# A change to a kernel

A Trainium2 kernel in raw Bass. Each change is traced through the code before it is run; then its result is given, and at the end why.

## The inputs

From the reference program:

~~~python
D_MODEL = 1024
BATCH = 1
SEQ = 512
DEPTH = 1
CHUNK = 64
POOL_GROUPS = 4
POOL_WINDOWS = (2, 4, 8, 16)
POOL_WIDTH = D_MODEL // 2
POOL_GROUP_DIM = POOL_WIDTH // POOL_GROUPS
SB_HEAD_DIM = 64
SB_HEADS = D_MODEL // 128
SB_WIDTH = SB_HEADS * SB_HEAD_DIM
SB_BLOCK = 128
MEM_LEN = 256
X_HEADS = 4
X_HEAD_DIM = D_MODEL // 16
X_WIDTH = X_HEADS * X_HEAD_DIM
N_BRANCHES = 3
D_FF = -(-8 * D_MODEL // (3 * 256)) * 256
RMS_EPS = 1e-6
IN_WIDTH = POOL_WIDTH + 3 * SB_WIDTH + X_WIDTH + N_BRANCHES * D_MODEL
DEPTH_2 = 2
N_MIXERS = 2
N_HGRN_LAYERS = (DEPTH_2 + 1) // 2
N_MLA_LAYERS = DEPTH_2 // 2
HGRN_EXPAND = 128
HGRN_HEADS = D_MODEL // HGRN_EXPAND
HGRN_VDIM = D_MODEL // HGRN_HEADS
HGRN_CHUNK = 64
MLA_HEADS = D_MODEL // 128
MLA_NOPE = 128
MLA_ROPE = 64
MLA_QK_HEAD = MLA_NOPE + MLA_ROPE
MLA_V_HEAD = 128
MLA_Q_LORA = D_MODEL // 4
MLA_KV_LORA = D_MODEL // 4
ROPE_THETA = 10000.0
Q_BLOCK = 128
D_FF_2 = 2816
FFN_CONV = 3
_drawn_inputs = setup_inputs
def setup_inputs(seed=0):
    out = dict(first_inputs(seed))
    for name, value in second_inputs(seed + 1).items():
        if name != "x":
            out[name + "_2"] = value
    return out
def setup_inputs(seed=0):
    import zlib
    import numpy as np
    out = dict(_drawn_inputs(seed))
    spreads = {}
    factors = {'pool_scale': 3.601,
     'norm_mem': 8.0,
     'norm_mix_post': 3.002,
     'norm_ffn_pre': 2.834,
     'norm_ffn_post': 4.221,
     'norm_mix_2': 5.392,
     'norm_ffn_2': 4.335,
     'hgrn_out_norm_2': 7.423,
     'mla_q_a_norm_2': 8.0,
     'mla_kv_a_norm_2': 8.0,
     'mla_q_norm_2': 8.0,
     'mla_k_norm_2': 8.0,
     'ffn_conv_b_2': 8.0}
    for name, (base, spread) in spreads.items():
        noise = np.random.default_rng([zlib.crc32(name.encode()), seed]).standard_normal(out[name].shape)
        drawn = base * np.exp(spread * noise) if base else spread * noise
        out[name] = __import__('jax').numpy.asarray(drawn.astype(out[name].dtype))
    for name, factor in factors.items():
        out[name] = (out[name] * factor).astype(out[name].dtype)
    return out
~~~

## The kernel

This version passes the check below. Parts that the changes do not touch are left out, as marked.

~~~python
from contextlib import ExitStack
import numpy as np
import concourse.bass as bass
from concourse import mybir
P = 128
S = 512
D = 1024
KD = D // P
M = 256
FF = 2816
NFF = FF // P
GROUPS = (12, NFF - 12)
# ... lines 13 to 15 left out
TILE = S
# ... lines 17 to 19 left out
SLOTS = 4
WIDE = 3
# ... lines 22 to 47 left out
class Signal:
    def __init__(self, sem):
        self.sem, self.n, self.table, self.counted = sem, 0, {}, False
    def mark(self, *event):
        self.n += 1
        assert self.table.setdefault(event, self.n) == self.n, event
        return self.sem, 1
    def at(self, *event):
        return self.sem, self.table[event] if self.counted else 0
class NoInstruction:
    def then_inc(self, sem, by):
        return self
# ... lines 60 to 68 left out
        self.unit, self.table, self.ahead = 0, None, False
    def wait_ge(self, sem, value):
        if self.real and self.met.get(id(sem), 0) < value:
            self.met[id(sem)] = value
            self.op.wait_ge(sem, value)
# ... lines 74 to 77 left out
class Memory:
    def __init__(self, nc, ctx):
# ... lines 80 to 84 left out
        self.h = sb("residual", KD * TILE)
# ... lines 86 to 92 left out
        self.rstd = sb("rstd", TILE)
        self.rstd2 = self.big[:, 19 * TILE:20 * TILE]
        self.small = sb("small", 64)
        self.g_bank = ctx.enter_context(nc.psum_tensor("ps_gemm", [P, 4 * 512], F32))
        self.a_bank = ctx.enter_context(nc.psum_tensor("ps_attend", [P, 4 * 512], F32))
        self.T = Signal(sem("s_tensor_done"))
        self.A = Signal(sem("s_scalar_done"))
        self.V = Signal(sem("s_vector_done"))
        self.U = Signal(sem("s_weights_used"))
        self.s_hi = sem("s_weights_high")
        self.s_lo = sem("s_weights_low")
        self.s_raw = [sem(f"s_weights_raw{j}") for j in range(SLOTS)]
# ... lines 105 to 110 left out
    def recount(self):
        for signal in (self.T, self.A, self.V, self.U):
# ... lines 113 to 118 left out
    def ab(self, b, w=512, off=0):
        return self.a_bank[:, b * 512 + off:b * 512 + off + w]
    def bank(self, b, w=512):
        return self.gb(b, w) if b < 4 else self.ab(b - 4, w)
    def big_tile(self, k, n=1):
        return self.big[:, k * TILE:(k + n) * TILE]
    def high_tile(self, k):
        return self.bigr[:, k * TILE:(k + 1) * TILE]
    def sq_tile(self, k, width=TILE):
        return self.sq[:, k * TILE:k * TILE + width]
def short_unit(m, u):
    return m.before <= u < m.before + N_SHORT
def high(m, s):
    if s.ahead:
        s.ahead = False
        return
    u = s.unit
    s.unit += 1
    if u >= m.n_units:
        return
    j, w = u % SLOTS, UNIT_S if short_unit(m, u) else UNIT
    s.wait_ge(m.s_raw[j], 16 * (u // SLOTS + 1))
# ... lines 141 to 146 stand in the diff
    t.wait_ge(m.s_lo, u + 1)
    return (u % SLOTS) * UNIT
def products(m, t, out, base, pairs, start=True, stop=True):
    for n, (blk, xh, xl) in enumerate(pairs):
        c = base + blk * P
        t.op.matmul(out, m.wh[:, c:c + P], xh, start=start and n == 0, stop=False, skip_group_check=True)
        t.op.matmul(out, m.wl[:, c:c + P], xh, start=False, stop=False, skip_group_check=True)
        ins = t.op.matmul(out, m.wh[:, c:c + P], xl, start=False, stop=stop and n == len(pairs) - 1,
                          skip_group_check=True)
    return ins
def pe_tile(m, t, event, out, xh, xl, quarters=range(4)):
    base = take_unit(m, t)
    w = TILE
    for q in quarters:
        pairs = [(kb, xh[:, kb * w:(kb + 1) * w], xl[:, kb * w:(kb + 1) * w]) for kb in (2 * q, 2 * q + 1)]
        ins = products(m, t, out, base, pairs, start=q == 0, stop=q == 3)
        if q == 3:
            ins.then_inc(*m.U.mark(*event))
            t.unit += 1
def pe_wide(m, t, kb, events, xh, xl):
    sl = slice(kb * TILE, (kb + 1) * TILE)
    bases = [take_unit(m, t, n) for n in range(WIDE)]
    for b, base in enumerate(bases):
        ins = products(m, t, m.gb(b), base, [(kb, xh[:, sl], xl[:, sl])], start=kb == 0, stop=kb == KD - 1)
        if kb == KD - 1:
            ins.then_inc(*m.U.mark(*events[b]))
    if kb == KD - 1:
        t.unit += WIDE
def pe_sum_over_partitions(m, t, event, out, src):
    t.op.matmul(out, m.col("ones", 0, P), src, start=True, stop=True).then_inc(*m.T.mark(*event))
def act_rstd(m, s, event, out, ps, size):
    s.op.activation(out, ps, ACT.Ln, bias=m.col("eps"), scale=1.0 / size).then_inc(*m.A.mark(*event, "ln"))
    s.wait_ge(*m.A.at(*event, "ln"))
    s.op.activation(out, out, ACT.Exp, scale=-0.5).then_inc(*m.A.mark(*event))
def act_operand(m, s, stage, j, src, hi, gain, width=TILE):
    s.op.activation(hi, src, ACT.Identity, scale=gain).then_inc(*m.A.mark(stage, "high", j))
    act_square(m, s, stage, j, src, width)
def act_square(m, s, stage, j, src, width=TILE):
# ... lines 185 to 189 left out
    s.op.activation(m.sq_tile(j % 2, width), src, ACT.Square).then_inc(*m.A.mark(stage, "square", j))
def dve_operand(m, v, stage, j, src, hi, lo, gain, width=TILE):
    v.wait_ge(*m.A.at(stage, "high", j))
    v.op.scalar_tensor_tensor(out=lo, in0=src, scalar=gain, in1=hi.bitcast(F32), op0=ALU.mult,
                              op1=ALU.subtract).then_inc(*m.V.mark(stage, "low", j))
    dve_square_sum(m, v, stage, j, width)
def dve_square_sum(m, v, stage, j, width=TILE):
# ... lines 197 to 199 left out
    if j > 1:
        v.wait_ge(*m.V.at(stage, "sum", j - 1))
    v.op.tensor_tensor(m.ss[:, 0:width], m.ss[:, 0:width], m.sq_tile(j % 2, width), ALU.add)\
        .then_inc(*m.V.mark(stage, "sum", j))
def residual_tile(m, j):
    sl = slice(j * TILE, (j + 1) * TILE)
    return m.h[:, sl], m.nh[:, sl], m.nl[:, sl]
# ... lines 207 to 222 stand in the diff
    return v.op.scalar_tensor_tensor(out=dst, in0=ps, scalar=scale, in1=m.rstd[:, 0:dst.shape[1]], op0=ALU.mult,
                                     op1=ALU.mult)
def pe_to_tokens(m, t, event, bank, src, blocks):
    for b in range(blocks):
        ins = t.op.transpose(bank[:, b * P:(b + 1) * P], src[:, b * P:(b + 1) * P], m.col("ident", 0, P))
    ins.then_inc(*m.T.mark(*event))
def memory_tiles(m, j):
    mem = m.big[:, 4 * TILE:8 * TILE]
    sl, lo = slice(j * M, (j + 1) * M), slice((KD + j) * M, (KD + j + 1) * M)
    return mem[:, sl], m.bigr[:, sl], m.bigr[:, lo]
def pe_memory(m, t):
    t.wait_ge(m.s_gains, 16)
    for j in range(4):
        base = take_unit(m, t)
        for kb in range(KD):
            _, hi, lo = memory_tiles(m, kb)
            t.wait_ge(*m.V.at("mem", "low", kb))
            ins = products(m, t, m.ab(j // 2, M, (j % 2) * M), base, [(kb, hi, lo)], start=kb == 0 and j % 2 == 0,
                           stop=kb == KD - 1)
        ins.then_inc(*m.U.mark("mem", j))
        t.unit += 1
    t.wait_ge(*m.V.at("mem", "sum", KD - 1))
    pe_sum_over_partitions(m, t, ("mem", "total"), m.ab(3, M), m.ss[:, 0:M])
def act_memory(m, s):
# ... lines 247 to 249 left out
    for j in range(KD):
        src, hi, _ = memory_tiles(m, j)
        act_operand(m, s, "mem", j, src, hi, m.col("g_mem", j), M)
        if j in (1, 3, 5):
            high(m, s)
    for _ in range(4):
        high(m, s)
    s.wait_ge(*m.T.at("mem", "total"))
    act_rstd(m, s, ("mem", "rstd"), m.rstd2[:, 0:M], m.ab(3, M), D)
def dve_memory(m, v):
    v.wait_ge(m.s_gains, 16)
    v.wait_ge(m.s_mem, 16)
    for j in range(KD):
        src, hi, lo = memory_tiles(m, j)
        dve_operand(m, v, "mem", j, src, hi, lo, m.col("g_mem", j), M)
def act_input(m, s):
    s.wait_ge(m.s_x, 16)
    for j in range(KD):
        src, hi, _ = residual_tile(m, j)
# ... lines 269 to 273 left out
def dve_input(m, v):
    v.wait_ge(m.s_x, 16)
    for j in range(KD):
        src, hi, lo = residual_tile(m, j)
        dve_operand(m, v, "in", j, src, hi, lo, m.col("g_mix_pre", j))
def dve_memory_values(m, v):
    v.wait_ge(*m.A.at("mem", "rstd"))
    for j in range(4):
        v.wait_ge(*m.U.at("mem", j))
# ... lines 283 to 290 left out
def act_memory_values(m, s):
    for j in range(2):
        s.wait_ge(*m.T.at("mem", "values", j))
        s.op.activation(m.big[:, (4 + j) * M:(5 + j) * M], m.ab(2, M), ACT.Copy).then_inc(*m.A.mark("mem", "values", j))
# ... lines 295 to 299 left out
    for _ in range(g + 1):
        src, dst = dst, (b if dst is a else a)
    return p, a, b, src, dst
def pe_pool(m, t, g):
    bank = pool_bank(g)
    *_, src, _ = pool_tiles(m, g)
    t.wait_ge(*m.V.at("pool", "mixed", g))
    t.op.matmul(m.gb(bank), m.col("w_mix", g * P, P), src, start=True, stop=True).then_inc(*m.T.mark("pool", g))
def act_pool(m, s, g):
# ... lines 309 to 311 left out
    s.op.activation(dst, m.gb(pool_bank(g)), ACT.Identity, scale=m.col("pool_scale", g))\
        .then_inc(*m.A.mark("pool", "scaled", g))
    s.wait_ge(*m.A.at("pool", "scaled", g))
    s.op.activation(m.bigr[:, o:o + TILE], dst, ACT.Copy).then_inc(*m.A.mark("pool", "high", g))
def dve_pool_low(m, v, g):
# ... lines 317 to 319 left out
    v.op.tensor_tensor(m.bigr[:, o + 4 * TILE:o + 5 * TILE], dst, m.bigr[:, o:o + TILE].bitcast(F32), ALU.subtract)\
        .then_inc(*m.V.mark("pool", "low", g))
def dve_pool(m, v, g):
    p, a, b, _, _ = pool_tiles(m, g)
    v.wait_ge(*m.U.at("pool", g))
    if g:
        v.wait_ge(*m.T.at("pool", g - 1))
        v.wait_ge(*m.V.at("pool", "low", g - 1))
# ... lines 328 to 344 left out
def pe_cross(m, t):
# ... lines 346 to 349 left out
    for tb in range(TB):
# ... lines 351 to 357 left out
        if tb < TB - 1:
            bank = pool_bank(tb + 1)
            if bank < 2:
                t.wait_ge(*m.V.at("cross", "q", bank))
# ... lines 362 to 380 left out
    for u in range(2):
        base = take_unit(m, t)
        for k in range(4):
            j = 4 * u + k
            t.wait_ge(*m.V.at("cross", "low", 1))
            t.wait_ge(*(m.A.at("cross", "kept", j - 4) if u else m.A.at("pool", "scaled", (k - 2) % 4)))
            pairs = [(2 * k + kb, m.high_tile(kb), m.high_tile(2 + kb)) for kb in range(2)]
            products(m, t, m.gb(k), base, pairs).then_inc(*(m.T.mark("cross", "kept", j) if k < 3 else
                                                            m.U.mark("cross", "kept", j)))
        t.unit += 1
def act_cross(m, s):
    _, _, _, prob, pt = cross_tiles(m)
# ... lines 393 to 412 left out
        s.op.activation(m.high_tile(j), m.ab(j), ACT.Copy).then_inc(*m.A.mark("cross", "high", j))
# ... lines 414 to 421 left out
def dve_cross(m, v):
    _, _, xq, prob, _ = cross_tiles(m)
# ... lines 424 to 434 left out
        v.op.tensor_scalar(nb, mx, -0.125, None, ALU.mult).then_inc(*m.V.mark("cross", "bias", tb))
# ... lines 436 to 455 left out
def pe_stick(m, t, i):
# ... lines 457 to 464 left out
        for kb in (0, 1, 3, 2):
# ... lines 466 to 468 left out
        for kb in range(TB):
# ... lines 470 to 475 left out
        for kb in range(TB):
# ... lines 477 to 484 left out
        for kb in range(TB):
# ... lines 486 to 510 left out
    base = take_unit(m, t)
    for half in range(2):
# ... lines 513 to 522 left out
        products(m, t, m.gb(2 + half), base, pairs).then_inc(*(m.U if half else m.T).mark("stick", "pooled", i, half))
    t.unit += 1
    values(1)
def act_stick(m, s, i):
    _, _, _, vtok, lg = stick_tiles(m)
# ... lines 528 to 540 left out
    def gates(half):
# ... lines 542 to 547 left out
        s.op.activation(m.sq_tile(half), m.sq_tile(half), ACT.Sigmoid).then_inc(*m.A.mark("stick", "gate2", i, half))
# ... lines 549 to 552 left out
    for _ in range(3):
# ... lines 554 to 557 left out
    s.op.activation(vtok, m.ab(3), ACT.Copy).then_inc(*m.A.mark("stick", "vtok", i))
# ... lines 559 to 568 left out
def dve_stick(m, v, i):
    q, k, vt, _, lg = stick_tiles(m)
# ... lines 571 to 577 left out
    def gates(half):
        v.wait_ge(*m.U.at("stick", "gate0", i, half))
        dve_scaled(m, v, keep[half], m.gb(0)).then_inc(*m.V.mark("stick", "gate0", i, half))
        v.wait_ge(*m.U.at("stick", "gate2", i, half))
        dve_scaled(m, v, m.sq_tile(half), m.gb(1)).then_inc(*m.V.mark("stick", "gate2", i, half))
        v.wait_ge(*m.A.at("stick", "gate2", i, half))
        v.wait_ge(*m.A.at("cross", "kept", 7))
        v.op.tensor_tensor(y(half), y(half), m.sq_tile(half), ALU.mult).then_inc(*m.V.mark("stick", "gated", i, half))
    def pooled(half):
        v.wait_ge(*(m.U if half else m.T).at("stick", "pooled", i, half))
# ... lines 588 to 592 left out
    for n, (name, dst) in enumerate((("q", q), ("k", k), ("v", vt))):
        v.wait_ge(*m.U.at("stick", name, i))
# ... lines 595 to 605 left out
    v.op.tensor_tensor(m.bigr[:, O_LOW + i * TILE:O_LOW + (i + 1) * TILE], m.ab(3),
                       m.bigr[:, O_HIGH + i * TILE:O_HIGH + (i + 1) * TILE].bitcast(F32), ALU.subtract)\
        .then_inc(*m.V.mark("stick", "low", i))
def pe_merge(m, t):
    for j in range(0, KD, 2):
        for n in range(2):
            t.wait_ge(*(m.V.at("merge", "gate", j - 2 + n) if j else m.V.at("stick", "gate0" if n == 0 else "gate2", 3, 1)))
            pe_tile(m, t, ("merge", "gate", j + n), m.gb(n), m.nh, m.nl)
        base = take_unit(m, t)
        t.wait_ge(*m.V.at("stick", "low", 3))
        for n in range(2):
# ... lines 617 to 619 left out
            products(m, t, m.gb(2 + n), base, pairs).then_inc(*(m.U if n else m.T).mark("merge", "out", j + n))
        t.unit += 1
def act_merge(m, s):
    for j in range(0, KD, 2):
        for n in range(2):
            high(m, s)
            s.tables(SIGMOID)
            s.wait_ge(*m.V.at("merge", "gate", j + n))
            s.op.activation(m.sq_tile(n), m.sq_tile(n), ACT.Sigmoid).then_inc(*m.A.mark("merge", "gate", j + n))
        high(m, s)
        for n in range(2):
            s.wait_ge(*m.V.at("merged", "all", j + n))
            s.op.activation(m.high_tile(j + n), m.big_tile(j + n), ACT.Copy).then_inc(*m.A.mark("merge", "high", j + n))
def dve_merge(m, v):
    for j in range(0, KD, 2):
        for n in range(2):
            v.wait_ge(*m.U.at("merge", "gate", j + n))
            if j:
                v.wait_ge(*m.V.at("merged", "all", j - 2 + n))
            dve_scaled(m, v, m.sq_tile(n), m.gb(n)).then_inc(*m.V.mark("merge", "gate", j + n))
        for n in range(2):
            y = m.big_tile(j + n)
            v.wait_ge(*(m.U if n else m.T).at("merge", "out", j + n))
            v.wait_ge(*m.A.at("merge", "gate", j + n))
# ... lines 644 to 647 left out
            v.op.tensor_tensor(y, y, m.sq_tile(n), ALU.add).then_inc(*m.V.mark("merged", "all", j + n))
            v.wait_ge(*m.A.at("merge", "high", j + n))
            v.op.tensor_tensor(m.high_tile(j + n + 8), y, m.high_tile(j + n).bitcast(F32), ALU.subtract)\
                .then_inc(*m.V.mark("merge", "low", j + n))
def pe_project_mix(m, t):
    t.wait_ge(*m.V.at("merge", "low", 7))
    for j in range(KD):
        if j < 4:
            t.wait_ge(*(m.V.at("merge", "gate", 6 + j) if j < 2 else m.V.at("merge", "gated", 4 + j)))
        else:
            t.wait_ge(*m.A.at("mixed", "kept", j - 4))
# ... lines 659 to 661 left out
def act_project_mix(m, s):
    for j in range(KD):
        f = m.big_tile(j)
        high(m, s)
        if j == 0:
            s.wait_ge(*m.V.at("merge", "low", 7))
        s.wait_ge(*m.U.at("mixed", j))
        s.op.activation(f, m.gb(j % 4), ACT.Copy).then_inc(*m.A.mark("mixed", "kept", j))
        s.wait_ge(*m.A.at("mixed", "kept", j))
# ... lines 671 to 673 left out
    act_rstd(m, s, ("mixed", "rstd"), m.rstd2, m.ab(3), D)
# ... lines 675 to 677 left out
def act_post_norm(m, s, stage, gain):
    for j in range(KD):
        src, hi, _ = residual_tile(m, j)
        s.wait_ge(*m.V.at(stage, "residual", j))
        act_operand(m, s, stage, j, src, hi, m.col(gain, j))
def dve_post_norm(m, v, before, stage, post_gain, gain):
    v.wait_ge(*m.A.at(before, "rstd"))
    for j in range(KD):
        f, (h, hi, lo) = m.big_tile(j), residual_tile(m, j)
# ... lines 687 to 689 left out
        v.op.tensor_tensor(h, h, f, ALU.add).then_inc(*m.V.mark(stage, "residual", j))
        if j:
            _, hi, lo = residual_tile(m, j - 1)
            dve_operand(m, v, stage, j - 1, m.h[:, (j - 1) * TILE:j * TILE], hi, lo, m.col(gain, j - 1))
    h, hi, lo = residual_tile(m, KD - 1)
    dve_operand(m, v, stage, KD - 1, h, hi, lo, m.col(gain, KD - 1))
def ffn_first(n, g, idx, half):
# ... lines 697 to 702 stand in the diff
    for g, count in enumerate(GROUPS):
        for idx in range(count):
            for half in range(2):
                b = 2 * (idx % 2) + half
                if ffn_first(n, g, idx, half):
                    continue
                if idx > 1:
                    t.wait_ge(*m.V.at(stage, "scaled", g, idx - 2, half))
                elif g and n == 0:
                    t.wait_ge(*m.A.at(stage, "kept", 0, b))
# ... lines 713 to 782 stand in the diff
            elif n == 0:
                s.wait_ge(*m.V.at(stage, "kept", g, j))
                act_square(m, s, stage + "out", j, m.big_tile(j))
            elif n == 1 and g:
                h, hi, _ = residual_tile(m, j)
                s.wait_ge(*m.V.at("mla", "residual", j))
                act_operand(m, s, "mla", j, h, hi, m.col("g_mix2_1", j))
        tile0 += count
    if n == 0:
        s.wait_ge(*m.T.at("ffn0out", "total"))
        act_rstd(m, s, ("ffn0out", "rstd"), m.rstd2, m.ab(3), D)
def dve_ffn(m, v, n):
    stage = f"ffn{n}"
    v.wait_ge(*m.A.at(stage, "rstd"))
# ... lines 797 to 805 stand in the diff
                    w = lambda tap: m.col(f"conv_w{n - 1}", 44 * tap + c)
                    v.wait_ge(*m.A.at(stage, "tap2", g, idx, half))
                    v.op.scalar_tensor_tensor(out=y[:, 1:S], in0=u[:, 0:S - 1], scalar=w(1), in1=y[:, 1:S], op0=ALU.mult,
                                              op1=ALU.add).then_inc(*m.V.mark(stage, "tap1", g, idx, half))
                    v.wait_ge(*m.V.at(stage, "tap1", g, idx, half))
                    v.op.scalar_tensor_tensor(out=y[:, 2:S], in0=u[:, 0:S - 2], scalar=w(0), in1=y[:, 2:S], op0=ALU.mult,
# ... lines 812 to 821 stand in the diff
            f, (h, _, _) = m.big_tile(j), residual_tile(m, j)
            if n == 0 and g:
                v.wait_ge(*ffn_out(m, stage, g, j))
                v.wait_ge(*m.A.at(stage, "kept", 0, KD - 1))
                v.op.tensor_tensor(f, f, m.bank(j), ALU.add).then_inc(*m.V.mark(stage, "kept", g, j))
                dve_square_sum(m, v, stage + "out", j)
            elif n == 1 and g:
                dve_residual(m, v, "mla", j, m.bank(j), ffn_out(m, stage, g, j), "g_mix2_1")
            elif n:
                v.wait_ge(*ffn_out(m, stage, g, j))
                if g:
                    v.wait_ge(*m.V.at(stage, "residual", 0, KD - 1))
                v.op.tensor_tensor(h, h, m.bank(j), ALU.add).then_inc(*m.V.mark(stage, "residual", g, j))
        tile0 += count
# ... lines 836 to 838 left out
def dve_residual(m, v, stage, j, ps, out, gain):
    h, _, _ = residual_tile(m, j)
    v.wait_ge(*out)
    v.op.tensor_tensor(h, h, ps, ALU.add).then_inc(*m.V.mark(stage, "residual", j))
    for k in ((j - 1,) if j < KD - 1 else (j - 1, j)):
        if k >= 0:
            src, hi, lo = residual_tile(m, k)
            dve_operand(m, v, stage, k, src, hi, lo, m.col(gain, k))
def pe_project_out(m, t, stage, first, rest):
    for j in range(WIDE, KD):
        if j == 3:
            t.wait_ge(*first)
        else:
            t.wait_ge(*m.V.at(stage, "residual", j - 4))
        pe_tile(m, t, (stage, "projected", j), m.gb(j % 4), *rest)
    for j in (4, 5, 6):
        t.wait_ge(*m.V.at(stage, "residual", j))
def act_project_out(m, s, stage, gain):
    for j in range(KD):
        if j >= WIDE:
            high(m, s)
        h, hi, _ = residual_tile(m, j)
        s.wait_ge(*m.V.at(stage, "residual", j))
        act_operand(m, s, stage, j, h, hi, m.col(gain, j))
def dve_project_out(m, v, stage, gain):
    for j in range(KD):
        dve_residual(m, v, stage, j, m.gb(j % 4), m.U.at(stage, "projected", j), gain)
def dve_lower_bounds(m, v):
    lb, e, oml = m.small[:, 16:24], m.small[:, 24:32], m.small[:, 32:40]
    raw = m.col("hgrn_lb", 0, 8)
    v.op.tensor_tensor(e, raw, raw, ALU.subtract).then_inc(*m.V.mark("bounds", "raw"))
# ... lines 870 to 874 left out
    v.op.tensor_tensor(lb, e, e, ALU.subtract).then_inc(*m.V.mark("bounds", "low"))
    v.wait_ge(*m.V.at("bounds", "low"))
# ... lines 877 to 884 left out
        self.key, self.qs, self.cum, self.sg, self.vt, self.vtok, self.diag, self.eg, self.kb, self.tmp, self.o = \
            (t(k) for k in range(11))
        self.xs = [t(11), t(12), t(17)]
        self.cross = m.big[:, 13 * TILE:13 * TILE + 768]
# ... lines 889 to 897 left out
def pe_attend(m, t, i):
    x = Head(m)
    t.wait_ge(*m.A.at("hgrn", "vtok", i))
    t.wait_ge(*m.V.at("hgrn", "kept", i, LAST))
# ... lines 902 to 906 left out
        ins = t.op.matmul(m.ab(3, b - a, (c + 1) * P), x.vtok[:, c * P:(c + 1) * P], x.cross[:, a:b], start=False,
                          stop=c == 2, skip_group_check=True)
# ... lines 909 to 912 left out
def pe_head(m, t, i):
    x = Head(m)
    def pair_scores(left, right, event, bank):
# ... lines 916 to 918 left out
        ins.then_inc(*m.T.mark(*event))
    if i:
        t.wait_ge(*m.V.at("hgrn", "v", i - 1))
        pe_tile(m, t, ("hgrn", "v", i), m.gb(2), m.nh, m.nl)
        pe_attend(m, t, i - 1)
        t.wait_ge(*m.V.at("hgrn", "g", i - 1))
    pe_tile(m, t, ("hgrn", "g", i), m.gb(3), m.nh, m.nl)
    t.wait_ge(*m.V.at("hgrn", "key", i))
    t.wait_ge(*m.A.at("hgrn", "q", i))
    if i:
        t.wait_ge(*m.V.at("hgrn", "kept", i - 1, LAST - 1))
    pair_scores(x.key, x.qs, ("hgrn", "own", i), 0)
    t.wait_ge(*m.V.at("hgrn", "factors", i, 0))
    t.wait_ge(*(m.A.at("hgrn", "o", i - 1) if i else m.A.at("hgrn", "rstd")))
# ... lines 933 to 939 left out
    last = i == KD - 1
    if not last:
        t.wait_ge(*m.V.at("hgrn", "f", i))
        pe_tile(m, t, ("hgrn", "f", i + 1), m.gb(0), m.nh, m.nl)
    else:
        t.wait_ge(*m.V.at("hgrn", "v", i))
        for kb in range(4):
            pe_project_step(m, t, kb)
    for n in range(1, len(LEVELS)):
        t.wait_ge(*m.V.at("hgrn", "factors", i, n))
        t.wait_ge(*(m.V.at("hgrn", "kept", i, n - 2) if n > 1 else m.V.at("hgrn", "kept_own", i)))
# ... lines 951 to 954 left out
            pe_tile(m, t, ("hgrn", "q", i + 1), m.gb(1), m.nh, m.nl, (n - 1,))
# ... lines 956 to 982 left out
def act_attend(m, s, i):
# ... lines 984 to 989 left out
    s.op.activation(x.o, m.ab(3), ACT.Copy).then_inc(*m.A.mark("hgrn", "o", i))
def act_finish(m, s, i):
# ... lines 992 to 998 left out
    s.op.activation(m.high_tile(i), x.o, ACT.Copy).then_inc(*m.A.mark("hgrn", "high_out", i))
def act_head(m, s, i):
# ... lines 1001 to 1009 left out
    s.op.activation(x.qs, x.qs, ACT.Silu).then_inc(*m.A.mark("hgrn", "q", i))
    if i:
        s.wait_ge(*m.V.at("hgrn", "g", i - 1))
        s.op.activation(x.sg, x.sg, ACT.Silu).then_inc(*m.A.mark("hgrn", "g", i - 1))
# ... lines 1014 to 1026 left out
    s.op.activation(x.vtok, m.ab(2), ACT.Copy).then_inc(*m.A.mark("hgrn", "vtok", i))
    last = i == KD - 1
# ... lines 1029 to 1032 left out
    s.op.activation(x.kb, x.kb, ACT.Exp).then_inc(*m.A.mark("hgrn", "to_end", i))
    for n in range(1, len(LEVELS)):
        if n + 2 < len(LEVELS):
            distances(n + 2)
        if n == 1:
            if not last:
                high(m, s)
            s.wait_ge(*m.T.at("hgrn", "cross", i))
# ... lines 1041 to 1047 stand in the diff
    s.tables(SILU)
    s.wait_ge(*m.V.at("hgrn", "g", KD - 1))
    s.op.activation(x.sg, x.sg, ACT.Silu).then_inc(*m.A.mark("hgrn", "g", KD - 1))
    act_attend(m, s, KD - 1)
    act_finish(m, s, KD - 1)
    for _ in range(WIDE):
        high(m, s)
    s.ahead = True
    act_project_out(m, s, "ffn1", "g_ffn2_0")
def dve_finish(m, v, i):
# ... lines 1058 to 1063 left out
    v.op.tensor_tensor(x.o, x.o, x.sg, ALU.mult).then_inc(*m.V.mark("hgrn", "gated", i))
    v.wait_ge(*m.A.at("hgrn", "high_out", i))
    v.op.tensor_tensor(m.high_tile(i + 8), x.o, m.high_tile(i).bitcast(F32), ALU.subtract)\
        .then_inc(*m.V.mark("hgrn", "low_out", i))
def dve_head(m, v, i):
    x = Head(m)
    def distances(n):
# ... lines 1071 to 1075 left out
        elif i:
            v.wait_ge(*m.T.at("hgrn", "pairs", i - 1, LAST - (LAST - n) % 3))
        v.op.tensor_tensor(x0, mid, g0, ALU.subtract)
        v.op.tensor_tensor(x1, g1, mid, ALU.subtract).then_inc(*m.V.mark("hgrn", "distances", i, n))
    def factors(n):
        w = LEVELS[n]
        (x0, x1), (k0, _), (_, q1) = halves(x.xs[n % 3], w), halves(x.key, w), halves(x.qs, w)
        v.wait_ge(*m.A.at("hgrn", "decays", i, n))
        v.op.tensor_tensor(x0, x0, k0, ALU.mult)
        v.op.tensor_tensor(x1, x1, q1, ALU.mult).then_inc(*m.V.mark("hgrn", "factors", i, n))
    def keep_level(n):
# ... lines 1087 to 1090 left out
        v.op.copy_predicated(part(x.diag), mask, part(m.ab(level_bank(n)))).then_inc(*m.V.mark("hgrn", "kept", i, n))
    def wait_only():
        v.op.tensor_copy(m.small[:, 48:49], m.small[:, 16:17])
    v.wait_ge(*m.U.at("hgrn", "f", i))
    dve_scaled(m, v, x.tmp, m.gb(0)).then_inc(*m.V.mark("hgrn", "f", i))
    v.wait_ge(*m.U.at("hgrn", "q", i))
# ... lines 1097 to 1101 left out
    v.op.tensor_scalar(x.key, x.tmp, -1.0, 1.0, ALU.mult, ALU.add).then_inc(*m.V.mark("hgrn", "key", i))
    v.op.tensor_scalar(x.tmp, x.tmp, 2.0 ** -63, None, ALU.max).then_inc(*m.V.mark("hgrn", "forget", i))
# ... lines 1104 to 1109 left out
    v.wait_ge(*m.U.at("hgrn", "v", i))
# ... lines 1111 to 1118 left out
    v.wait_ge(*m.U.at("hgrn", "g", i))
# ... lines 1120 to 1126 left out
    v.op.tensor_tensor(blocks(x.kb), end, blocks(x.cum), ALU.subtract).then_inc(*m.V.mark("hgrn", "to_end", i))
# ... lines 1128 to 1130 left out
    v.op.tensor_tensor(x.kb, x.kb, x.key, ALU.mult).then_inc(*m.V.mark("hgrn", "decayed", i))
# ... lines 1132 to 1135 left out
    for n in range(1, len(LEVELS)):
# ... lines 1137 to 1139 left out
        v.wait_ge(*(m.V.at("hgrn", "kept", i, n - 2) if n > 1 else m.V.at("hgrn", "kept_own", i)))
# ... lines 1141 to 1146 left out
    v.wait_ge(*m.V.at("hgrn", "kept", i, LAST - 1))
    wait_only()
    keep_level(LAST)
def dve_recurrence(m, v):
# ... lines 1151 to 1153 left out
    v.wait_ge(*m.A.at("hgrn", "rstd"))
# ... lines 1155 to 1158 left out
def act_rope(m, s):
    cos, sin, ang = m.big[0:64, 18 * TILE:19 * TILE], m.big[0:64, 19 * TILE:20 * TILE], m.big[0:64, 16 * TILE:17 * TILE]
    s.tables(TRIG)
    s.wait_ge(*m.V.at("rope", "angle"))
    s.op.activation(sin, ang, ACT.Sin)
    s.op.activation(cos, ang, ACT.Sin, scale=0.5).then_inc(*m.A.mark("rope", "half"))
def dve_rope(m, v):
# ... lines 1166 to 1181 left out
    v.op.tensor_scalar(k, k, magic, None, ALU.subtract).then_inc(*m.V.mark("rope", "reduced", 0))
# ... lines 1183 to 1194 left out
class Latent:
    def __init__(self, m):
        t = m.big_tile
        self.kr, self.krsq, self.krot = t(0), t(1), t(2)
        self.qn, self.qr, self.kn, self.krn, self.vt, self.vtok, self.tmp, self.qrr = (t(k) for k in range(3, 11))
        self.rq, self.rk, self.cos, self.sin = m.rstd[:, :], t(11), t(18), t(19)
        self.sqq, self.sqk, self.sqt = m.ss[:, :], m.sq_tile(0), m.sq_tile(1)
        self.probs = [m.big[:, 12 * TILE + o:12 * TILE + o + w] for o, w in ((0, 128), (128, 256), (384, 384), (768, 512))]
        self.pt = m.big[:, 15 * TILE:15 * TILE + ZW]
        self.high = lambda k: m.high_tile(k)
        self.low = lambda k: m.high_tile(4 + k)
def pe_latent(m, t):
    x = Latent(m)
    pe_norm_start(m, t, "mla", [("mla", "in", j) for j in range(WIDE)])
    pe_tile(m, t, ("mla", "in", 3), m.gb(3), m.nh, m.nl)
    t.wait_ge(*m.V.at("mla", "sum_in", 1))
    pe_sum_over_partitions(m, t, ("mla", "total_in", 1), m.ab(3), m.ss[:, :])
    t.wait_ge(*m.V.at("mla", "in", 0))
    pe_tile(m, t, ("mla", "in", 4), m.gb(0), m.nh, m.nl)
    t.wait_ge(*m.V.at("mla", "sum_in", 3))
    pe_sum_over_partitions(m, t, ("mla", "total_in", 3), m.ab(3), m.ss[:, :])
    t.wait_ge(*m.V.at("mla", "kr"))
    t.wait_ge(*m.A.at("mla", "rstd_in", 3))
    t.op.matmul(m.ab(3), m.col("swap", 0, P), x.kr, start=True, stop=True).then_inc(*m.T.mark("mla", "swap_k"))
# ... lines 1219 to 1225 stand in the diff
        dst = m.big_tile(2 + j) if j < 4 else x.kr
        s.wait_ge(*m.V.at("mla", "in", j))
        if j == 4:
            s.op.activation(x.krsq, x.kr, ACT.Square).then_inc(*m.A.mark("mla", "square_in", 4))
            return
        if j == 2:
            s.wait_ge(*m.T.at("mla", "total_in", 1))
        s.op.activation(m.sq_tile(1) if j % 2 else m.ss[:, :], dst, ACT.Square).then_inc(*m.A.mark("mla", "square_in", j))
        if j % 2:
# ... lines 1235 to 1238 left out
            for k in (j - 1, j):
                s.wait_ge(*m.V.at("mla", "normed_in", k))
                s.op.activation(x.high(k), m.big_tile(2 + k), ACT.Copy).then_inc(*m.A.mark("mla", "high_in", k))
def dve_latent(m, v):
    x = Latent(m)
    v.wait_ge(*m.A.at("mla", "rstd"))
    for j in range(5):
        dst = m.big_tile(2 + j) if j < 4 else x.kr
        v.wait_ge(*m.U.at("mla", "in", j))
        dve_scaled(m, v, dst, m.gb(j % 4)).then_inc(*m.V.mark("mla", "in", j))
        if j in (1, 3):
            v.wait_ge(*m.A.at("mla", "square_in", j))
            v.op.tensor_tensor(m.ss[:, :], m.ss[:, :], m.sq_tile(1), ALU.add).then_inc(*m.V.mark("mla", "sum_in", j))
            v.wait_ge(*m.A.at("mla", "rstd_in", j))
            for k in (j - 1, j):
                a = m.big_tile(2 + k)
# ... lines 1255 to 1257 left out
                v.op.tensor_tensor(x.low(k), a, x.high(k).bitcast(F32), ALU.subtract)\
# ... lines 1259 to 1261 left out
    dve_rotate(m, v, x.krot, x.kr, m.ab(3), m.big_tile(3), ("mla", "kr"), m.T.at("mla", "swap_k"), ("mla", "krot"))
def dve_rotate(m, v, dst, src, swapped, tmp, ready, swap, event):
# ... lines 1264 to 1266 left out
    v.op.tensor_tensor(dst[R64, :], src[R64, :], x.cos[R64, :], ALU.mult).then_inc(*m.V.mark(*event, "cos"))
    v.wait_ge(*swap)
    v.op.tensor_tensor(tmp[R64, :], swapped[R64, :], x.sin[R64, :], ALU.mult).then_inc(*m.V.mark(*event, "sin"))
    v.wait_ge(*m.V.at(*event, "sin"))
    v.op.tensor_tensor(dst[R64, :], dst[R64, :], tmp[R64, :], ALU.add).then_inc(*m.V.mark(*event))
def pe_front(m, t, h):
    x = Latent(m)
    for b in range(4):
        base = take_unit(m, t)
# ... lines 1276 to 1283 left out
        products(m, t, m.gb(b), base, [(kb, x.high(blk0 + kb), x.low(blk0 + kb)) for kb in range(2)])\
            .then_inc(*m.U.mark("mla", "front", h, b))
        t.unit += 1
def act_front(m, s, h):
    x = Latent(m)
    for _ in range(4):
        high(m, s)
    s.wait_ge(*m.U.at("mla", "front", h, 1))
# ... lines 1292 to 1296 left out
    s.wait_ge(*m.U.at("mla", "front", h, 2))
# ... lines 1298 to 1302 left out
    s.op.activation(x.qr, m.gb(1), ACT.Copy).then_inc(*m.A.mark("mla", "q", h))
def dve_front(m, v, h):
    x = Latent(m)
    v.wait_ge(*m.A.at("mla", "square_q", h, 1))
    v.op.tensor_tensor(x.sqq, x.sqq, x.sqt, ALU.add).then_inc(*m.V.mark("mla", "sum_q", h))
    v.wait_ge(*m.A.at("mla", "square_k", h))
    v.op.tensor_tensor(x.sqk, x.sqk, x.krsq, ALU.add).then_inc(*m.V.mark("mla", "sum_k", h))
    v.wait_ge(*m.U.at("mla", "front", h, 3))
# ... lines 1311 to 1314 left out
    v.op.tensor_copy(x.vt, m.gb(3)).then_inc(*m.V.mark("mla", "v", h))
# ... lines 1316 to 1348 left out
    v.op.tensor_tensor(x.krn[R64, :], x.krot[R64, :], x.rk[R64, :], ALU.mult).then_inc(*m.V.mark("mla", "k_rope", h))
# ... lines 1350 to 1353 left out
def act_values(m, s, h):
# ... lines 1355 to 1358 left out
    s.op.activation(x.vtok, m.gb(3), ACT.Copy).then_inc(*m.A.mark("mla", "vtok", h))
def pe_scores(m, t, h):
    x = Latent(m)
    t.wait_ge(*m.V.at("mla", "normed", h))
    for qb in range(TB):
        n = (qb + 1) * P
        if h:
            t.wait_ge(*(m.V.at("mla", "kept", h - 1) if qb == 3 else m.A.at("mla", "pt", h - 1)))
# ... lines 1367 to 1387 left out
        v.op.tensor_reduce(mx[:, qb:qb + 1], m.ab(qb, (qb + 1) * P), AX_X, ALU.max).then_inc(*m.V.mark("mla", "max", h, qb))
# ... lines 1389 to 1395 left out
        ins = v.op.tensor_scalar(x.probs[qb], x.probs[qb], sm[:, qb:qb + 1], None, ALU.mult)
# ... lines 1397 to 1401 left out
        for kb in range(qb + 1):
# ... lines 1403 to 1405 left out
def act_probs(m, s, h):
# ... lines 1407 to 1410 left out
    s.op.activation(x.pt, m.ab(0, ZW), ACT.Copy).then_inc(*m.A.mark("mla", "pt", h))
# ... lines 1412 to 1415 left out
    for kb in range(TB):
        w = S - kb * P
        ins = t.op.matmul(m.ab(3, w, kb * P), x.vtok[:, kb * P:(kb + 1) * P], x.pt[:, ZOFF[kb]:ZOFF[kb] + w],
                          start=kb == 0, stop=kb == 3, skip_group_check=True)
    ins.then_inc(*m.T.mark("mla", "out", h))
def act_keep(m, s, h):
    s.wait_ge(*m.T.at("mla", "out", h))
    s.op.activation(m.high_tile(8 + h), m.ab(3), ACT.Copy).then_inc(*m.A.mark("mla", "kept", h))
def dve_keep(m, v, h):
    v.wait_ge(*m.A.at("mla", "kept", h))
    v.op.tensor_tensor(m.high_tile(16 + h), m.ab(3), m.high_tile(8 + h).bitcast(F32), ALU.subtract)\
        .then_inc(*m.V.mark("mla", "kept", h))
def pe_latent_step(m, t, kb):
    t.wait_ge(*m.V.at("mla", "kept", kb))
# ... lines 1430 to 1447 left out
    for kb in range(4):
# ... lines 1449 to 1456 left out
def act_heads(m, s):
# ... lines 1458 to 1471 left out
    for _ in range(WIDE):
        high(m, s)
    s.ahead = True
# ... lines 1475 to 1494 left out
    pe_ffn(m, t, 0)
    pe_post_ffn(m, t)
    pe_recurrence(m, t)
    pe_ffn(m, t, 1)
    pe_latent(m, t)
    pe_heads(m, t)
    pe_ffn(m, t, 2)
# ... lines 1502 to 1508 stand in the diff
        act_stick(m, s, i)
    act_merge(m, s)
    act_project_mix(m, s)
    act_post_norm(m, s, "ffn0", "g_ffn_pre")
    act_ffn(m, s, 0)
    act_post_norm(m, s, "hgrn", "g_mix2_0")
    act_recurrence(m, s)
# ... lines 1516 to 1540 left out
def gpsimd_program(m, g):
    for u in range(m.n_units):
        j, w = u % SLOTS, UNIT_S if short_unit(m, u) else UNIT
        sl = slice(j * UNIT, j * UNIT + w)
        g.wait_ge(m.s_hi, u + 1)
        g.op.tensor_tensor(m.wl[:, sl], m.raw[:, sl], m.wh[:, sl].bitcast(F32), ALU.subtract).then_inc(m.s_lo, 1)
def sync_program(m, q):
    q.op.dma_start(m.par[:, 0:FIRST_COLS], m.dram_par[:, 0:FIRST_COLS]).then_inc(m.s_gains, 16)
    q.op.dma_start(m.big[:, 4 * TILE:8 * TILE], m.dram_memory).then_inc(m.s_mem, 16)
    for u in range(m.n_units):
        j, w = u % SLOTS, UNIT_S if short_unit(m, u) else UNIT
        src, k = unit_source(m, u)
        if u >= SLOTS:
            q.wait_ge(m.s_lo, u - SLOTS + 1)
# ... lines 1555 to 1560 left out
    for j in range(KD):
        sl = slice(j * TILE, (j + 1) * TILE)
        q.wait_ge(*m.V.at("ffn2", "residual", 1, j))
        q.op.dma_start(m.dram_out[:, sl], m.h[:, sl]).then_inc(m.s_out, 16)
    q.wait_ge(m.s_out, 16 * KD)
def weight_units(w):
# ... lines 1567 to 1570 left out
    def ffn(w_in, w_down):
# ... lines 1572 to 1594 left out
    hgrn = w["hgrn_w_in_2"][0]
# ... lines 1596 to 1603 left out
    mla = w["mla_w_in_2"][0]
    full += [tile(mla, j * P) for j in range(4)] + [tile(mla, 4 * P, 64)]
    before = len(full)
# ... lines 1607 to 1658 left out
def build(nc, n_full, before):
    dram = lambda name, shape, dt=F32, kind="ExternalInput": nc.dram_tensor(name, shape, dt, kind=kind).ap()
    with ExitStack() as ctx:
        m = Memory(nc, ctx)
        m.n_units, m.before = n_full + N_SHORT, before
# ... lines 1664 to 1676 left out
        def _(sync):
            sync_program(m, Lane(sync))
        @block.gpsimd
        def _(gpsimd):
            gpsimd_program(m, Lane(gpsimd))
        @block.scalar
        def _(scalar):
            scalar_program(m, Lane(scalar))
        @block.vector
        def _(vector):
            vector_program(m, Lane(vector))
        @block.tensor
        def _(tensor):
# ... lines 1690 to 1694 left out
    full, short, before = weight_units(w)
# ... lines 1696 to 1708 left out
~~~

## The check

Each version is built for the chip and then run in the instruction-level simulator with its race detector on. The run must end, and the outputs must be finite and agree with the reference within bounds. A version can fail by a data race, a semaphore race, a deadlock, NaN or inf, wrong values, a read of memory that it has not written, or a refusal by the build. The simulator fills memory that was never written with NaN and refuses most reads of bytes that still belong to an earlier tile.

## Change 1, to the kernel above

~~~diff
--- before.py
+++ after.py
@@ -141,6 +141,11 @@
     if u >= SLOTS:
         s.wait_ge(m.U.sem, u - SLOTS + 1)
     s.op.activation(m.wh[:, j * UNIT:j * UNIT + w], m.raw[:, j * UNIT:j * UNIT + w], ACT.Copy).then_inc(m.s_hi, 1)
+def unit_of(m, *event):
+    return m.U.table[event] - 1
+def high_to(m, s, u):
+    while s.unit <= min(u, m.n_units - 1):
+        high(m, s)
 def take_unit(m, t, ahead=0):
     u = t.unit + ahead
     t.wait_ge(m.s_hi, u + 1)
@@ -207,16 +212,20 @@
 def pe_norm_start(m, t, stage, events):
     for kb in range(KD):
         t.wait_ge(*m.V.at(stage, "low", kb))
+        if stage == "mla" and kb == 0:
+            t.wait_ge(*m.V.at(stage, "residual", WIDE - 1))
         pe_wide(m, t, kb, events, m.nh, m.nl)
     t.wait_ge(*m.V.at(stage, "sum", KD - 1))
     pe_sum_over_partitions(m, t, (stage, "total"), m.ab(3), m.ss[:, :])
-def act_norm_start(m, s, stage):
-    for _ in range(1 + WIDE):
-        high(m, s)
-    s.ahead = True
+def act_norm_start(m, s, stage, first):
+    first = unit_of(m, *first)
+    high_to(m, s, first + WIDE + 1)
     s.tables(LOGEXP)
     s.wait_ge(*m.T.at(stage, "total"))
     act_rstd(m, s, (stage, "rstd"), m.rstd[:, :], m.ab(3), D)
+    if not stage.startswith("ffn"):
+        high_to(m, s, first + 2 * WIDE)
+        s.ahead = True
 def dve_scaled(m, v, dst, ps, scale=1.0):
     if scale == 1.0:
         return v.op.tensor_tensor(dst, ps, m.rstd[:, 0:dst.shape[1]], ALU.mult)
@@ -697,6 +706,22 @@
     return g == 0 and 2 * idx + half < WIDE
 def ffn_operand(m, idx):
     return m.high_tile(idx), m.high_tile(idx + 12)
+def ffn_y(m, n, idx, half):
+    return m.ab(2 * (idx % 2) + half) if n else m.big_tile(8 + 2 * (idx % 2) + half)
+def ffn_gate(m, idx):
+    return m.big_tile(8 + 2 * (idx % 2))
+def ffn_product(m, n, idx):
+    return ffn_y(m, n, idx, 1) if n else ffn_gate(m, idx)
+def pe_down_bank_free(m, t, n, g, b):
+    stage, count = f"ffn{n}", GROUPS[g]
+    if b < 4:
+        t.wait_ge(*m.V.at(stage, "scaled", g, count - 2 + b // 2, b % 2))
+    elif n:
+        t.wait_ge(*m.V.at(stage, "low", g, count - 2 + (b - 4) // 2))
+    elif g:
+        t.wait_ge(*m.A.at(stage, "kept", 0, b))
+    else:
+        t.wait_ge(*m.A.at(stage, "rstd"))
 def pe_ffn(m, t, n):
     stage = f"ffn{n}"
     pe_norm_start(m, t, stage, [(stage, "up", 0, k // 2, k % 2) for k in range(WIDE)])
@@ -713,70 +738,75 @@
                 elif g:
                     t.wait_ge(*m.V.at(stage, "residual", 0, b))
                 pe_tile(m, t, (stage, "up", g, idx, half), m.gb(b), m.nh, m.nl)
-        for idx in range(count - 2):
+        bases = take_unit(m, t), take_unit(m, t, 1)
+        quads = ((0, 1), (2, 3), (4, 5, 6, 7)) if n else ((4, 5, 6, 7), (0, 1, 2, 3))
+        for quad in quads:
+            for idx in range(2):
+                t.wait_ge(*m.V.at(stage, "low", g, idx))
+                for b in quad:
+                    if idx == 0:
+                        pe_down_bank_free(m, t, n, g, b)
+                    ins = products(m, t, m.bank(b), bases[idx], [(b, *ffn_operand(m, idx))], start=idx == 0, stop=False)
+                if quad == quads[-1]:
+                    ins.then_inc(*m.U.mark(stage, "down", g, idx))
+        t.unit += 2
+        for idx in range(2, count - 2):
             base = take_unit(m, t)
             t.wait_ge(*m.V.at(stage, "low", g, idx))
             for b in range(KD):
-                if idx == 0 and b < 4:
-                    t.wait_ge(*m.V.at(stage, "scaled", g, count - 2 + b // 2, b % 2))
-                elif idx == 0 and g and n == 0:
-                    t.wait_ge(*m.A.at(stage, "kept", 0, b))
-                elif idx == 0 and g:
-                    t.wait_ge(*m.V.at(stage, "residual", 0, b))
-                elif idx == 0:
-                    t.wait_ge(*m.A.at(stage, "rstd"))
-                ins = products(m, t, m.bank(b), base, [(b, *ffn_operand(m, idx))], start=idx == 0, stop=False)
+                ins = products(m, t, m.bank(b), base, [(b, *ffn_operand(m, idx))], start=False, stop=False)
             ins.then_inc(*m.U.mark(stage, "down", g, idx))
             t.unit += 1
         bases = take_unit(m, t), take_unit(m, t, 1)
         t.wait_ge(*m.V.at(stage, "low", g, count - 1))
+        if n:
+            for b in range(KD):
+                ins = products(m, t, m.bank(b), bases[0], [(b, *ffn_operand(m, count - 2))], start=False, stop=False)
+            ins.then_inc(*m.U.mark(stage, "down", g, count - 2))
         for b in range(KD):
-            ins = products(m, t, m.bank(b), bases[0], [(b, *ffn_operand(m, count - 2))], start=False, stop=False)
-            if b == KD - 1:
-                ins.then_inc(*m.U.mark(stage, "down", g, count - 2))
+            if not n:
+                ins = products(m, t, m.bank(b), bases[0], [(b, *ffn_operand(m, count - 2))], start=False, stop=False)
+                if b == KD - 1:
+                    ins.then_inc(*m.U.mark(stage, "down", g, count - 2))
             products(m, t, m.bank(b), bases[1], [(b, *ffn_operand(m, count - 1))], start=False)\
                 .then_inc(*(m.T if b < KD - 1 else m.U).mark(stage, "out", g, b))
         t.unit += 2
 def ffn_out(m, stage, g, b):
     return (m.T if b < KD - 1 else m.U).at(stage, "out", g, b)
-def ffn_y(m, idx, half):
-    return m.big_tile(8 + 2 * (idx % 2) + half)
 def act_ffn(m, s, n):
     stage = f"ffn{n}"
-    act_norm_start(m, s, stage)
+    act_norm_start(m, s, stage, (stage, "up", 0, 0, 0))
     tile0 = 0
     for g, count in enumerate(GROUPS):
         s.tables(SILU)
         for idx in range(count):
-            gate = ffn_y(m, idx, 0)
             for half in range(2):
-                y, c = ffn_y(m, idx, half), 22 * half + tile0 + idx
-                if not ffn_first(n, g, idx, half):
-                    high(m, s)
+                y, c = ffn_y(m, n, idx, half), 22 * half + tile0 + idx
                 s.wait_ge(*m.V.at(stage, "scaled", g, idx, half))
                 if n:
-                    if g or idx > 1:
-                        s.wait_ge(*m.V.at(stage, "product" if half else "low", *((g, idx - 2) if idx > 1 else
-                                                                                 (g - 1, GROUPS[0] - 2 + idx))))
+                    if idx > 1:
+                        s.wait_ge(*(m.V.at(stage, "low", g, idx - 2) if half else m.A.at(stage, "silu", g, idx - 2)))
+                    elif g:
+                        s.wait_ge(*m.V.at(stage, "residual", 0, 4 + 2 * idx + half))
                     s.op.activation(y, m.sq_tile(half), ACT.Identity, bias=m.col(f"conv_b{n - 1}", c),
                                     scale=m.col(f"conv_w{n - 1}", 88 + c)).then_inc(*m.A.mark(stage, "tap2", g, idx, half))
+                high_to(m, s, unit_of(m, stage, "up", g, idx, half) + SLOTS)
                 if half == 0:
                     if n:
                         s.wait_ge(*m.V.at(stage, "tap0", g, idx, half))
-                    s.op.activation(gate, gate, ACT.Silu).then_inc(*m.A.mark(stage, "silu", g, idx))
+                    s.op.activation(ffn_gate(m, idx), y, ACT.Silu).then_inc(*m.A.mark(stage, "silu", g, idx))
             s.wait_ge(*m.V.at(stage, "product", g, idx))
             if g:
                 s.wait_ge(*ffn_out(m, stage, 0, KD - 1))
-            s.op.activation(m.high_tile(idx), gate, ACT.Copy).then_inc(*m.A.mark(stage, "high", g, idx))
+            s.op.activation(m.high_tile(idx), ffn_product(m, n, idx), ACT.Copy).then_inc(*m.A.mark(stage, "high", g, idx))
         if g:
             s.tables(LOGEXP)
-        for idx in range(count - 1):
-            high(m, s)
-            if n == 1 and g == 0 and idx == 8:
-                act_rope(m, s)
+        last = unit_of(m, stage, "out", g, KD - 1)
+        if n == 1 and g == 0:
+            high_to(m, s, last - 3)
+            act_rope(m, s)
+        high_to(m, s, last + (SLOTS - 1 if n else SLOTS - 2))
         for j in range(KD):
-            if j == (KD - 3 if n else KD - 1):
-                high(m, s)
             if n == 0 and g == 0:
                 s.wait_ge(*ffn_out(m, stage, g, j))
                 s.op.activation(m.big_tile(j), m.bank(j), ACT.Copy).then_inc(*m.A.mark(stage, "kept", g, j))
@@ -797,9 +827,9 @@
     tile0 = 0
     for g, count in enumerate(GROUPS):
         for idx in range(count):
-            gate = ffn_y(m, idx, 0)
+            x = ffn_product(m, n, idx)
             for half in range(2):
-                b, y, u, c = 2 * (idx % 2) + half, ffn_y(m, idx, half), m.sq_tile(half), 22 * half + tile0 + idx
+                b, y, u, c = 2 * (idx % 2) + half, ffn_y(m, n, idx, half), m.sq_tile(half), 22 * half + tile0 + idx
                 v.wait_ge(*m.U.at(stage, "up", g, idx, half))
                 dve_scaled(m, v, u if n else y, m.gb(b)).then_inc(*m.V.mark(stage, "scaled", g, idx, half))
                 if n:
@@ -812,10 +842,10 @@
                                               op1=ALU.add).then_inc(*m.V.mark(stage, "tap0", g, idx, half))
             v.wait_ge(*m.A.at(stage, "silu", g, idx))
             v.wait_ge(*m.V.at(stage, "tap0" if n else "scaled", g, idx, 1))
-            v.op.tensor_tensor(gate, gate, ffn_y(m, idx, 1), ALU.mult).then_inc(*m.V.mark(stage, "product", g, idx))
+            v.op.tensor_tensor(x, ffn_gate(m, idx), ffn_y(m, n, idx, 1), ALU.mult).then_inc(*m.V.mark(stage, "product", g, idx))
             hi, lo = ffn_operand(m, idx)
             v.wait_ge(*m.A.at(stage, "high", g, idx))
-            v.op.tensor_tensor(lo, gate, hi.bitcast(F32), ALU.subtract).then_inc(*m.V.mark(stage, "low", g, idx))
+            v.op.tensor_tensor(lo, x, hi.bitcast(F32), ALU.subtract).then_inc(*m.V.mark(stage, "low", g, idx))
         if n == 1 and g == 0:
             dve_rope(m, v)
         for j in range(KD):
@@ -1041,7 +1071,7 @@
             s.op.activation(x.cross, m.ab(1, 768), ACT.Copy).then_inc(*m.A.mark("hgrn", "cross", i))
 def act_recurrence(m, s):
     x = Head(m)
-    act_norm_start(m, s, "hgrn")
+    act_norm_start(m, s, "hgrn", ("hgrn", "f", 0))
     act_lower_bounds(m, s)
     for i in range(KD):
         act_head(m, s, i)
@@ -1219,7 +1249,7 @@
     t.wait_ge(*m.V.at("mla", "low_in", 3))
 def act_latent(m, s):
     x = Latent(m)
-    act_norm_start(m, s, "mla")
+    act_norm_start(m, s, "mla", ("mla", "in", 0))
     for j in range(5):
         if j >= WIDE:
             high(m, s)
@@ -1502,7 +1532,7 @@
 def scalar_program(m, s):
     act_memory(m, s)
     act_input(m, s)
-    act_norm_start(m, s, "in")
+    act_norm_start(m, s, "in", ("cross", "q", 0))
     act_memory_values(m, s)
     act_cross(m, s)
     for i in range(4):
~~~

### Trace

1. The hunks in order:
- `unit_of` and `high_to` are new; they turn an event of `U` into a weight unit and convert up to it.
- `pe_norm_start` gains a wait on `"residual", WIDE - 1` for `mla`. `act_norm_start` converts up to `first + 4`, then for non-ffn stages up to `first + 6` after the rstd.
- `ffn_y` moves to `m.ab(0..3)` for n = 1, 2. `ffn_gate` is big tile 8 or 10; `ffn_product` is the half-1 y in PSUM.
- The PE down products of idx 0 and 1 are split into bank groups behind `pe_down_bank_free`; for n > 0 the last two idx are split as well.
- `act_ffn` uses absolute unit targets, new WAR waits and a new rope position. `dve_ffn` uses the new operands.
- Callers pass a first event: `cross q 0`, `hgrn f 0`, `mla in 0`.

2. Helpers. `U.mark` is called once per unit, so `table[event] - 1` is the unit number, provided the counting pass has filled the PE's table before ACT is traced. The body of `recount` is left out, so that order is not visible. In `high_to`, a set `s.ahead` costs one empty trip (`s.ahead = False`, `return`), then `s.unit` grows up to `m.n_units - 1`. The loop ends.

3. Is the number of units converted ahead preserved for the relative `high` calls that remain in the heads and projections? `act_memory` makes 3 + 4 = 7 conversions against 4 memory units, so a lead of 3 enters `in`. The old norm start added 4, reaching `first + 6`; the new one ends at `first + 2 * WIDE` = `first + 6`, also with `ahead`. The old ffn made 4 + 20 + 12 + 30 = 66 conversions for its 66 units (24 + 12 + 20 + 10), keeping the lead at 3. So `hgrn` and `mla` leave the norm at the same unit as before. The `in` case rests on `("cross", "q", 0)` being the first wide event; that list is left out. `pe_cross` waits `V.at("cross", "q", bank)` for banks 0 and 1, which fits.

4. Can the norm start hang? `high(first + 4)` waits for `U >= first + 1`, marked by `pe_wide` at kb = 7. That needs units `first..first+2`, converted earlier, and the `low` events, whose ACT `high` events were issued before. `high(first + 6)` needs `first + 2` used, marked at the same kb = 7. No cycle.

5. ffn1 units relative to f: ups 0–23, downs 24–35, ups 36–55, downs 56–65.
- Start: conversion to 4; PE needs 0–3 before any `scaled`.
- idx 0 half 0: target 4, nothing to do. Half 1: target 5 needs unit 1 used, already implied by `scaled(0,0,1)`.
- Middle, idx 6 half 0 (unit 12): target 16 needs 12 used, implied by its own `scaled`.
- idx 11 half 1: target 27 needs 23 used; ready.
- After `high(0,11)` is issued, `last` = 35. `high_to(32)` needs unit 28 used. Units 24 and 25 are marked in the last bank group, after `low(0,11)`, which needs only work already issued. Units 26–28 follow.
- `act_rope` waits for DVE, which does `dve_rope` after its loop; nothing printed there waits for the PE.
- `high_to(38)` needs 34 used. For n > 0 the mark of `count - 2` follows eight products on `bases[0]`, with 35 converted after 31 was used. No cycle.
- Group 1: units 36–38 are ready; `scaled(1,0,0)` needs only 36; target 40 then converts 39 and 40. At the end `last` = 65 and the target is 68, needing 64 used. For n = 2 the target is capped.
- n = 0 targets `last + 2`, needing unit `last - 2` used; PE can supply that without ACT's later `kept` copies.

6. Are the weight slots held long enough? With idx 0 and 1 open together, both marks come in `quad == quads[-1]`, idx 0 first, after their last reads. Slot reuse waits `U >= u - 3`. The Trainium skill's TensorE page says matmuls complete in program order, so those marks cover the earlier bank groups.

7. Down banks for n > 0. Banks 0–3 wait for `scaled` of `count - 2` and `count - 1`, whose parities are 0 and 1 (10, 11 and 8, 9). Banks 4, 5 wait for `low(count - 2)`, and 6, 7 for `low(count - 1)`. `low` is the last reader of the half-1 y; the half-0 y was read by `silu`, which precedes the product and hence `low`. For n = 0 the first group is 4–7, waiting for rstd or `kept(0,b)`, as before. `start=idx == 0` opens each bank once and each output fills its bank, so no group clears another's bits.

8. Operand legality in PSUM. `tap1` and `tap0` have `in0` in `sq` and `in1` = y in PSUM. The product has gate in SBUF and y in PSUM. `low` has x in PSUM and `hi` in SBUF. Each has one PSUM tensor input, as the Trainium skill's PSUM page requires, and y is a 512-column fp32 bank, so the 4-byte write rule holds. ACT reads and writes PSUM legally; the gate goes to SBUF.

9. Is y overwritten while in use? For idx > 1, half 0 waits `silu(idx - 2)`, the last reader of that bank; half 1 waits `low(idx - 2)`. At g = 1, idx 0 and 1 wait `residual(0, 4 + 2*idx + half)`, the DVE read of exactly that bank. At g = 0, `ab(3)` was read by the rstd `Ln`, which ACT waited on; the other banks' earlier use precedes the residuals, rstd and `scaled`. The gate tile is rewritten by `silu(idx)` after ACT waited `product(idx - 2)`. All ordered.

10. Bank collisions between ACT and DVE: while ACT's `silu` reads half 0, DVE works on half 1. `high` and `low` of half 1 are chained by `A.at("high")`, and the next idx uses the other pair of banks. Product in place waits `tap0(…,1)`; `high` waits the product. Closed.

11. Earlier conversion of `mla` units could let `pe_wide` overwrite banks too soon. `low` 0 follows only residual 1, while residual 2 still reads bank 2. The added `t.wait_ge(*m.V.at(stage, "residual", WIDE - 1))` closes it; bank 3 is written after `low` 7. In `hgrn`, the lows follow the rstd over all `kept` sums, so its banks are free. In ffn2, `for j in (4, 5, 6)` covers banks 0–2, and `low` 7 covers bank 3. The group 1 ups still wait `residual(0, b)`.

12. Weighing: no cycle, unordered access or illegal operand follows from the printed lines. The riskiest new access is PE's down product into banks 6 and 7 over y, closed by `low(g, count - 1)`; the next is the `mla` bank 2 overwrite, closed by the residual wait. The residual uncertainty is the unseen counting order and the unseen first wide event. The forecast is a pass.

Verdict before the run: it passes the check (chance of passing: 86 in 100).

### Result

The version passed the check. It also gave the right result on a Trainium2 chip.

## Why change 1 passed

A near version failed with a data race:

~~~text
PsumBankConflict: PSUM bank conflict (core 0): PE WRITE(ps_gemm) and the earlier DVE READ(ps_gemm) both use PSUM bank 2, partitions 0-31, and nothing orders them: the earlier instruction is DVE instruction #1045 and engine PE is only synchronized with DVE instructions through #1044.
Prior Instruction I-6026 : DVE TensorTensor wait:S[s_tensor_done]>=185 out=[dt.float32@residual_set+1024:[[4096, 128], [1, 512]]] in=[dt.float32@residual_set+1024:[[4096, 128], [1, 512]], dt.float32@ps_gemm_set+1024:[[2048, 128], [1, 512]]] op=AluOpType.add  update:S[s_vector_done]++1
[cut]
~~~

From that version to this one:

~~~diff
--- before.py
+++ after.py
@@ -213,4 +213,6 @@
     for kb in range(KD):
         t.wait_ge(*m.V.at(stage, "low", kb))
+        if stage == "mla" and kb == 0:
+            t.wait_ge(*m.V.at(stage, "residual", WIDE - 1))
         pe_wide(m, t, kb, events, m.nh, m.nl)
     t.wait_ge(*m.V.at(stage, "sum", KD - 1))
~~~

The weak spot is PSUM bank 2 as `pe_norm_start` opens the `mla` stage. In `dve_residual`, `low` 0 is issued after residual 1 and before residual 2, so waiting on `"low", kb` at kb = 0 orders only residuals 0 and 1. `pe_wide` then writes banks 0, 1 and 2 at once. The added `t.wait_ge(*m.V.at(stage, "residual", WIDE - 1))` is a wait on residual 2, the reader of bank 2.

The near version lacks only this. Its message names a DVE add reading `residual_set+1024` and `ps_gemm_set+1024`: at 512 elements each, tile 2 and bank 2. PE is synchronized through #1044 (likely `low` 0); the add is #1045.

The old kernel had no such wait. There the third wide unit was converted at `if j == (KD - 3 if n else KD - 1)`, j = 5, after ACT had waited for residual 4, and `pe_wide` takes all three units first. Change 1 converts through `last + SLOTS - 1` before that loop, so the incidental order went.

The deciding rule, two engines on one bank and quadrant need an order, comes from the message and the Trainium skill's PSUM page. The near version on a chip: not run.

The trace in hindsight. The forecast was right. Step 11 decided it: it found that "`low` 0 follows only residual 1, while residual 2 still reads bank 2" and closed it with the added wait, as the near version's message confirms. It did not name the old late conversion at j = 5.

Recounted: 4 + 20 + 12 + 30 = 66 conversions, and targets 32, 38 and 68 need units 28, 34 and 64 used.

Steps 2 and 3 rested on left-out lines (`recount`, the first wide event), as did the `hgrn` and `ffn2` parts of step 11. The pass settles for this build that the counts are filled in time and no wait deadlocks.

To carry over. When a change converts weights earlier, check whether the late conversion was also what kept a matmul off a PSUM bank still being read. For a routine that opens several banks at once, compare its first wait with the last reader of every bank.
